# A change to a kernel

A Trainium2 kernel in Tile. Each change is traced through the code before it is run; then its result is given, and at the end why.

## The inputs

From the reference program:

~~~python
D_MODEL = 1024
BATCH = 1
SEQ = 1024
DEPTH = 1
DEC_BATCH = 8
DEC_SEQ = 8
PAST_LEN = 4096
PAGE_SIZE = 128
HEAD_DIM = 64
ATTN_W = D_MODEL // 2
CONV_W = D_MODEL // 4
POOL_W = D_MODEL - ATTN_W - CONV_W
MIX_W = ATTN_W + CONV_W + POOL_W
N_Q_HEADS = ATTN_W // HEAD_DIM
N_KV_HEADS = 2
Q_PER_KV = N_Q_HEADS // N_KV_HEADS
KV_W = N_KV_HEADS * HEAD_DIM
N_BRANCH = 3
CONV_HEADS = CONV_W // HEAD_DIM
CONV_K = 3
CONV_BUF = CONV_K - 1
POOL_WINDOWS = (2, 4, 8, 16)
POOL_GROUPS = len(POOL_WINDOWS)
POOL_GW = POOL_W // POOL_GROUPS
POOL_BUF = max(POOL_WINDOWS) - 1
CMP_BLOCK = 32
CMP_STRIDE = 16
SLC_BLOCK = 64
N_SLC = 16
WINDOW = 512
SLC_QBLOCK = 64
WIN_QBLOCK = 128
FFN_HIDDEN = -(-(8 * D_MODEL) // (3 * 256)) * 256
IN_WIDTHS = (ATTN_W,) + (KV_W,) * 6 + (N_Q_HEADS * N_BRANCH,) + (CONV_W,) * 3 + (POOL_W,)
IN_W = sum(IN_WIDTHS)
IN_SPLITS = tuple(np.cumsum(IN_WIDTHS)[:-1].tolist())
EPS = 1e-6
NEG = -1e30
FORCE = 1e4
ATTN_SCALE = HEAD_DIM ** -0.5
~~~

The reference program's inputs, by name, type and shape:

~~~text
x_prompt: float32 [1, 1024, 1024]
x_sample: float32 [8, 8, 1024]
cache_nsa_kv: float32 [1, 320, 128, 4, 2, 64]
state_win_kv: float32 [1, 8, 512, 2, 2, 64]
state_conv: float32 [1, 8, 2, 256]
state_pool: float32 [1, 8, 15, 256]
page_table: int32 [8, 32]
c_prompt: float32 [1, 1024]
c_sample: float32 [8, 1024]
norm_mix: float32 [1, 1024]
norm_ffn: float32 [1, 1024]
w_ada: float32 [1, 1024, 6144]
b_ada: float32 [1, 6144]
w_in: float32 [1, 1024, 2328]
w_out: float32 [1, 1024, 1024]
q_norm: float32 [1, 64]
k_norm: float32 [1, 3, 64]
cmp_pe: float32 [1, 2, 32, 64]
cmp_w1: float32 [1, 2, 2048, 64]
cmp_w2: float32 [1, 2, 64, 64]
conv_w: float32 [1, 3, 256]
conv_bias: float32 [1, 256]
pool_w: float32 [1, 4, 64, 64]
pool_scale: float32 [1, 256]
w_up: float32 [1, 1024, 5632]
w_down: float32 [1, 2816, 1024]
~~~

## The kernel

This version passes the check below. Parts that the changes do not touch are left out, as marked.

~~~python
from contextlib import ExitStack
import concourse.bass as bass
import concourse.tile as tile
from concourse import mybir
from concourse._compat import with_exitstack
F32 = mybir.dt.float32
F32R = mybir.dt.float32r
BF16 = mybir.dt.bfloat16
I32 = mybir.dt.int32
AF = mybir.ActivationFunctionType
OP = mybir.AluOpType
AX = mybir.AxisListType
PSUM = bass.MemoryType.PSUM
DRAM = bass.MemoryType.DRAM
P = 128
D = 1024
KT = D // P
SEQ = 1024
# ... lines 19 to 22 left out
CHUNKS = [(0, 384), (384, 384), (768, 320)]
HALF = 272
# ... lines 25 to 36 left out
NEG = -1e30
# ... lines 38 to 43 left out
ORDER = ["q0", "q1", "q2", "q3", "ks", "kw", "kc", "vc", "cg0", "ch0", "bg0", "cg1", "ch1", "bg1", "p0", "p1"]
# ... lines 45 to 55 left out
class Kernel:
# ... lines 57 to 62 left out
    def use(self, eng, cost, ready=0.0, table=None):
        if table is not None and table != self.table:
            self.table = table
            cost += 1.3
        self.t[eng] = max(self.t[eng], ready) + cost
        return self.t[eng]
# ... lines 69 to 83 left out
    def hold(self, test):
        n = 0
        while not test():
            n += 1
            assert n < 100000
            yield self.t["pe"] + 0.25
# ... lines 90 to 140 left out
    def split(self, hi, lo, src, n, ready=0.0, eng="dve"):
        self.last_hi = self.nc.scalar.activation(hi, src, AF.Copy)
        r = self.use("act", 0.09 + n * 0.00084, ready)
        return self.combine(lo, src, hi.bitcast(F32), OP.subtract, n, r, eng)
# ... lines 145 to 153 left out
    def pool(self, name, side="right", **kw):
        return self.tc.tile_pool(name=name, bufs=1, side=side, reuse_waits="tile", **kw)
    def constants(self):
# ... lines 157 to 164 left out
        self.pt = c.tile([1, NB * PAGES], I32, name="pt")
# ... lines 166 to 169 left out
        nc.gpsimd.affine_select(out=ident, in_=ident, compare_op=OP.not_equal, fill=1.0, base=0,
                                pattern=[[-1, P]], channel_multiplier=1)
# ... lines 172 to 183 left out
    def constants2(self):
# ... lines 185 to 190 left out
        nc.vector.tensor_scalar(self.qgain, qg, 0.125, None, op0=OP.mult)
# ... lines 192 to 197 left out
    def pool_counts(self):
        nc, c = self.nc, self.c
        with self.pool("ctmp") as tp:
            self.pcnt = c.tile([P, 2, 16], F32, name="pcnt")
            pc = tp.tile([P, 16], F32, name="pc")
            nc.gpsimd.iota(pc, pattern=[[1, 16]], base=1, channel_multiplier=0, allow_small_or_imprecise_dtypes=True)
            pm = tp.tile([P, 2, 16], F32, name="pm")
            for k, wd in enumerate((2, 4, 8, 16)):
                h = slice(64 * (k % 2), 64 * (k % 2) + 64)
                nc.vector.tensor_scalar(pm[h, k // 2], pc[h], float(wd), None, op0=OP.min)
            nc.vector.reciprocal(self.pcnt, pm)
    def masks(self, c):
        nc = self.nc
        with self.pool("ctmp") as tp:
            z = tp.tile([P, P], F32, name="z")
            nc.gpsimd.memset(z, 0.0)
            def mask(out, n, pattern, base, cm, op):
                m = tp.tile([P, P], F32, name="m", bufs=3)
                nc.gpsimd.affine_select(out=m[:, :n], in_=z[:, :n], compare_op=op, fill=NEG, base=base,
                                        pattern=pattern, channel_multiplier=cm)
# ... lines 218 to 220 left out
            mask(self.m_slc[:, SEQ - P:], P, [[-1, P]], 0, 1, OP.is_ge)
# ... lines 222 to 225 left out
            self.m_cmp = c.tile([P, 63], BF16, name="m_cmp")
            nc.gpsimd.memset(self.m_cmp, 0.0)
            mask(self.m_cmp[:, 55:], 8, [[-16, 8]], -15, 1, OP.is_ge)
            self.rowok = c.tile([P, 1], F32, name="rowok")
            nc.gpsimd.memset(self.rowok, 1.0)
            nc.gpsimd.affine_select(out=self.rowok, in_=self.rowok, compare_op=OP.is_ge, fill=0.0, base=-31,
# ... lines 232 to 285 stand in the diff
        nc.scalar.dma_start(ct, self.i["cT"])
        self.sc = self.c.tile([P, KT, 32], F32, name="sc")
        nc.scalar.activation(self.sc, ct, AF.Silu)
    def ada_rounds(self, pool, rs, bufs, eng, tag):
        nc = self.nc
        steps = [(r, kq) for r in rs for kq in range(4)]
# ... lines 292 to 306 left out
        for i, (r, kq) in enumerate(steps):
# ... lines 308 to 332 left out
            if r == 1:
                nc.vector.scalar_tensor_tensor(self.s1, self.mod[:, r], 1.0,
                                               self.norm1[:, :, None].to_broadcast([P, KT, 9]), op0=OP.add, op1=OP.mult)
# ... lines 336 to 344 left out
    def norm_load(self, c, x):
        c0, n = CHUNKS[c]
        self.x_load = self.nc.sync.dma_start(x, self.i["xT"][:, :, c0:c0 + n])
        return x, self.use("dma", n * 4096 / 380e3, self.t["pe"]) + 2.0
    def norm_scale(self, pool, c, rs, x, r, tag="b"):
        nc = self.nc
        n = CHUNKS[c][1]
        yield r
        yield from self.hold(lambda: c < 2 or 1 in self.rs)
# ... lines 354 to 373 left out
    def modulate(self, c, x, hi, lo, at):
        nc = self.nc
        c0, n = CHUNKS[c]
        s, sh = self.s1, self.mod[:, 0]
        yield from self.hold(lambda: c in self.rs and 1 in self.ada_at)
# ... lines 379 to 381 left out
        if np_ < n:
            r3 = lambda a: a.rearrange("p k (b t) -> p k b t", t=NT)
            v = x[:, :, np_:n]
            nc.vector.tensor_tensor(v, v, rs[:, None, np_:n].to_broadcast([P, KT, n - np_]), op=OP.mult)
            nc.vector.tensor_tensor(r3(v), r3(v), s[:, :, 1:9][:, :, :, None].to_broadcast([P, KT, NB, NT]), op=OP.mult)
            self.use("dve", 1.3)
        for k in range(KT):
            t = x[:, k, :np_]
            nc.vector.scalar_tensor_tensor(t, t, s[:, k, 0:1], rs[:, :np_], op0=OP.mult, op1=OP.mult)
            self.use("dve", n * 0.00107 + 0.15)
        yield from self.hold(lambda: 0 in self.ada_at and (c == 0 or c - 1 in self.h_done))
        yield self.ada_at[0] - 0.3
        for k in range(KT):
            t = x[:, k, :np_]
            hk, lk = hi[:, k, :np_], lo[:, k, :np_]
# ... lines 397 to 402 left out
        if np_ < n:
            nc.vector.tensor_tensor(r3(v), r3(v), sh[:, :, 1:9][:, :, :, None].to_broadcast([P, KT, NB, NT]), op=OP.add)
            r = self.use("dve", 0.7)
            hk, lk = hi[:, :, np_:n], lo[:, :, np_:n]
# ... lines 407 to 437 left out
        return self.stream.tile([P, 8, 256], F32, name="stream", bufs=3)
    def gather(self, dst, name, b, p0, n, share=0):
        nc = self.nc
        E = mybir.EngineType
        for eng, et, a, m in ((nc.sync, E.SP, 0, n - share), (nc.gpsimd, E.Pool, n - share, share)):
            if m:
                _, regs = nc.values_load_multi_w_load_instructions(
                    self.pt[0:1, b * PAGES + p0 + a:b * PAGES + p0 + a + m], engines=[et], min_val=0,
                    max_val=NPOOL - 1, skip_runtime_bounds_check_because="page tables hold page numbers of the pool")
# ... lines 447 to 454 left out
    def compress(self, pool, batches, ahead):
        nc = self.nc
        last = batches[-1] * 4 + 3 + ahead
        yield from self.hold(lambda: self.tok_last)
        if self.w1 is None:
            yield from self.compress_setup(pool)
        for b in batches:
            yield from self.hold(lambda: self.post_free)
# ... lines 463 to 488 left out
    def compress_evac(self, uv, vt, pre, half, n=16):
        nc = self.nc
        src = uv.rearrange("p v (n g c) -> p v g n c", g=2, c=8)
        dst = slice(half * 16, half * 16 + n)
# ... lines 493 to 502 left out
    def compress_prompt(self, pool):
        nc = self.nc
        yield from self.hold(lambda: self.cmp_done == EARLY)
# ... lines 506 to 514 left out
        yield from self.hold(lambda: self.post_free)
# ... lines 516 to 525 left out
    def compress_post(self, pool, b, vt, pre, r, w=256):
# ... lines 527 to 537 left out
        for kv in range(2):
            s = slice(64 * kv, 64 * kv + 64)
# ... lines 540 to 570 left out
        nc.vector.scalar_tensor_tensor(key, f(ko), self.kgain[:, 0:1], f(sq), op0=OP.mult, op1=OP.mult)
# ... lines 572 to 574 left out
        else:
            nc.gpsimd.dma_start(self.cmp_d[b], kv)
            self.cmp_done = b + 1
    def weights(self, pool, srcs, bufs=2, raw_bufs=2, lo_eng="dve"):
# ... lines 579 to 587 left out
        def split():
            i = st["s"]
            if i < len(srcs):
# ... lines 591 to 593 left out
                hi = pool.tile([P, D], F32R, name="w_hi", bufs=bufs)
                lo = pool.tile([P, D], F32R, name="w_lo", bufs=bufs)
                r = self.split(hi, lo, t, D, at, lo_eng)
                v = lambda a: a.rearrange("p (k m) -> p k m", m=P)
                st["hl"][i] = (v(hi), v(lo), r)
# ... lines 599 to 617 left out
    def token_part(self, pool, h):
        nc = self.nc
        hi = pool.tile([P, KT, 280], F32R, name="wt_hi")
        lo = pool.tile([P, KT, 280], F32R, name="wt_lo")
        yield from self.hold(lambda: self.wt_raw)
        for half, (raw, at) in enumerate(self.wt_raw):
            s = slice(half * 4, half * 4 + 4)
            yield at
            r = self.split(hi[:, s], lo[:, s], raw, 1120, at, "pool")
        yield r
        for j in range(9):
            c0 = j * P if j < 8 else T - P
            ch = next(k for k, (a, n) in enumerate(CHUNKS) if a <= c0 and c0 + P <= a + n)
            yield from self.hold(lambda: ch in self.h_done)
            yield max(self.h_at[ch])
            s = slice(c0 - CHUNKS[ch][0], c0 - CHUNKS[ch][0] + P)
            acc = self.bank()
            for k in range(KT):
                last = self.mm3(acc[:, :280], (h[ch][0][:, k, s], h[ch][1][:, k, s]), (hi[:, k], lo[:, k]),
# ... lines 637 to 646 left out
    def head_norm(self, pool, out, acc, n, gain, tag="b", done=None):
        nc = self.nc
        with self.tc.high_priority(offset=AHEAD):
# ... lines 650 to 653 left out
        with self.tc.high_priority(offset=AHEAD):
# ... lines 655 to 659 left out
            self.last_scale = nc.vector.scalar_tensor_tensor(out, acc, gain, sq[:, :n], op0=OP.mult, op1=OP.mult)
# ... lines 661 to 664 left out
    def conv_steps(self, pool, j):
# ... lines 666 to 673 left out
        def cg(ch, acc):
            c0, n = CHUNKS[ch]
# ... lines 676 to 678 left out
        def ch_(ch, acc):
            c0, n = CHUNKS[ch]
            np_ = min(n, SEQ - c0)
            nc.vector.tensor_tensor(u[:, 2 + c0:2 + c0 + np_], acc[:, :np_], cgs[ch][:, :np_], op=OP.mult)
            y = ys[ch] = pool.tile([P, 384], F32, name="cy", bufs=3)
            parts = [(y[:, :np_], lambda k: u[:, c0 + k:c0 + k + np_])]
            if np_ < n:
                nc.vector.tensor_tensor(us[:, :, 2:], r(acc, np_, n), r(cgs[ch], np_, n), op=OP.mult)
                parts.append((r(y, np_, n), lambda k: us[:, :, k:k + NT]))
            for yy, uu in parts:
                nc.vector.tensor_scalar(yy, uu(0), wj[:, 0:1], self.convb[:, j:j + 1], op0=OP.mult, op1=OP.add)
                for k in (1, 2):
                    nc.vector.scalar_tensor_tensor(yy, uu(k), wj[:, k:k + 1], yy, op0=OP.mult, op1=OP.add)
# ... lines 692 to 695 left out
        def bg(ch, acc):
            c0, n = CHUNKS[ch]
            nc.vector.tensor_tensor(ys[ch][:, :n], ys[ch][:, :n], acc, op=OP.mult)
# ... lines 699 to 701 left out
    def pooling_steps(self, pool, j):
# ... lines 703 to 705 left out
        for g in range(2):
            s = slice(64 * g, 64 * g + 64)
# ... lines 708 to 714 left out
        def step(ch, acc):
            c0, n = CHUNKS[ch]
# ... lines 717 to 723 left out
        def finish(r):
# ... lines 725 to 732 left out
            full = slice(0, P)
            double(s, e, 1, full)
            if j == 0:
                double(s2, s, 2, slice(64, P))
            else:
                double(s2, s, 2, full)
                double(s, s2, 4, full)
                double(s2, s, 8, slice(64, P))
            yield self.t["dve"]
            for g, sg in enumerate((s, s2)):
                r_ = slice(64 * g, 64 * g + 64)
                iw = 1.0 / (2 << (2 * j + g))
                f = pool.tile([P, 16], F32, name="pe_f", bufs=2)
                nc.vector.tensor_tensor(f[r_], sg[r_, 15:31], self.pcnt[r_, j], op=OP.mult)
                nc.vector.tensor_tensor(f[r_], f[r_], e[r_, 15:31], op=OP.subtract)
                nc.vector.scalar_tensor_tensor(e[r_, 15:], sg[r_, 15:], iw, e[r_, 15:], op0=OP.mult, op1=OP.subtract)
                nc.vector.tensor_copy(e[r_, 15:31], f[r_])
            yield self.use("dve", 4.0) + 0.3
            for c0, n in CHUNKS:
# ... lines 752 to 756 left out
                y = pool.tile([P, 384], F32, name="py")
# ... lines 758 to 762 left out
    def input_projection(self, h):
        nc = self.nc
        yield from self.hold(lambda: self.ada_loaded >= 8)
# ... lines 766 to 771 left out
        with self.pool("tok", "left") as tp:
            yield from self.token_part(tp, h)
        yield from self.hold(lambda: self.ahead)
# ... lines 775 to 778 left out
        order = ["kc", "vc", "cg0", "ch0", "bg0", "cg1", "ch1", "bg1", "p0", "ks", "p1", "kw", "q0", "q1", "q2", "q3"]
        self.ada2 = self.pool("ada2", "left")
        self.ada_pool = self.ada2.__enter__()
        with self.pool("z", "left") as z:
            load, split, get = self.weights(z, [self.i["win"][ORDER.index(n)] for n in order], raw_bufs=2, bufs=2)
            def tiles(names, step):
# ... lines 785 to 791 stand in the diff
                        self.z_steps += 1
                        if ch == 0:
                            split()
            def kcv(nm, ch, acc, c0, n):
                self.evac(self.kcv[:, nm == "vc", c0:c0 + n], acc, n)
            def qk(nm, ch, acc, c0, n):
                if nm[0] == "q":
                    out, gain, done = self.q[:, int(nm[1]), c0:c0 + n], self.qgain[:, 0:1], None
                else:
                    j = int(nm == "kw")
# ... lines 802 to 809 left out
            yield from self.hold(lambda: self.formed == 1)
# ... lines 811 to 814 left out
            with self.pool("conv") as cv:
                for j in range(2):
                    st = dict(zip(("cg", "ch", "bg"), self.conv_steps(cv, j)))
                    yield from tiles([n + str(j) for n in ("cg", "ch", "bg")],
                                     lambda nm, ch, acc, c0, n: st[nm[:2]](ch, acc))
            with self.pool("pooling") as pl:
                self.pooled = 0
                for j, names in ((0, ["ks"]), (1, ["kw"])):
                    step = self.pooling_steps(pl, j)
                    yield from tiles(["p" + str(j)], lambda nm, ch, acc, c0, n: step(ch, acc))
                    yield from tiles(names, qk)
                    yield from self.hold(lambda: self.pooled > j)
            with self.pool("pre") as pp:
                self.spawn(0.6, self.up_weights_ahead(pp, 1))
                yield from tiles(["q0", "q1", "q2", "q3"], qk)
                yield from self.hold(lambda: self.formed == 2)
            yield from self.hold(lambda: self.prompt_at and self.heads == 18 and 5 in self.ada_at)
            hn_.__exit__(None, None, None)
        self.ada2.__exit__(None, None, None)
    def first_ahead(self):
        yield from self.hold(lambda: self.front_done)
# ... lines 836 to 838 left out
    def up_weights_ahead(self, pool, j):
# ... lines 840 to 843 left out
        at = self.use("dma", 2.9, self.t["pe"]) + 2.0
        src = self.up_operands(raw[:, 0], raw[:, 1])
        last = None
        for y, x in enumerate(PRODUCTS):
# ... lines 848 to 860 left out
    def late_ada(self):
# ... lines 862 to 875 left out
        for i, (r, k) in enumerate(steps):
# ... lines 877 to 902 left out
            if r == 4:
                nc.vector.scalar_tensor_tensor(self.s2, self.mod[:, 4], 1.0,
                                               self.norm2[:, :, None].to_broadcast([P, KT, 9]), op0=OP.add, op1=OP.mult)
# ... lines 906 to 914 left out
    def prompt_attention(self, pool):
# ... lines 916 to 918 left out
        for u, (j, half, br) in enumerate(units):
            if half == 0 and br == "slc":
                if j:
                    self.query_parts(self.query_pool, j)
            yield from self.hold(lambda: self.v_done >= u - 1)
            yield from self.scores(pool, u, j, half, br)
    def query_parts(self, pool, j):
        self.query_pool = pool
        self.qs = [pool.tile([P, 4, P], F32R, name=x, bufs=2) for x in ("qh", "ql")]
        self.split(*self.qs, self.q[:, :, j * P:(j + 1) * P], 512)
    def scores(self, pool, u, j, half, br):
# ... lines 930 to 935 left out
        if br == "slc":
            kj, off = 0, (0 if j < 7 else 64)
            seg = [(1, 64 - off, ns)] + ([(0, 0, nc_)] if j < 7 else [])
            lo, hi, mask, m0 = off, 64 + ns, self.m_slc, SEQ - ns - 64
        else:
            kj, off = 1, 64 + w0
            seg = [(2, 0, nw)] + ([(0, nw, nc_)] if j == 7 else [])
            lo, hi = 64 + w0, 64 + ns
            mask, m0 = (self.m_edge, -64 - w0) if j >= 4 else (self.m_slc, SEQ - ns - 64)
        cut = [lo, hi] if hi - lo <= 512 else [lo, lo + (hi - lo + 127) // 128 * 64, hi]
# ... lines 946 to 956 left out
        Pt = pool.tile([P, 4, SEQ], F32, name="P", bufs=2)
        ready = 0.0
        K = self.K[kj]
        for hl in range(2):
# ... lines 961 to 963 left out
            for x, (pieces, parts) in enumerate(banks):
# ... lines 965 to 967 left out
                def score(g, a, p0, n, z):
                    s = slice(64 * g, 64 * g + 64)
# ... lines 970 to 983 left out
            for y, (b, col, n) in enumerate(seg):
# ... lines 985 to 990 left out
                if b == 0 and j == 0:
                    nc.vector.tensor_tensor(sy[:, :, 2:3], sy[:, :, 2:3], self.rowok[:, :, None].to_broadcast([P, 2, 1]), op=OP.mult)
                gate = self.gates[:, j].rearrange("p (g c) -> p g c", g=2)[:, :, 3 * r + b:3 * r + b + 1]
                nc.vector.tensor_tensor(sy[:, :, 3:4], sy[:, :, 2:3], gate, op=OP.mult)
                td = self.use("dve", 0.15, ta + 0.1)
                for g in range(2):
# ... lines 997 to 1002 stand in the diff
        nc = self.nc
        w0 = max(0, j - 4)
        tiles = []
        for (b, col, n) in seg:
            if b == 0:
                tiles.append((col, n, [self.vcp[0:n, 64 * g:64 * g + 64] for g in range(2)]))
# ... lines 1009 to 1014 left out
        yield from self.hold(lambda: self.v_done == u)
# ... lines 1016 to 1020 left out
        def pv():
            pt, _, some = q.pop(0)
            self.together([lambda x=x, n=n, v=v, col=col, g=g: self.mm(
                A[64 * g:64 * g + 64, 0:256], v[g], pt[:n, x, 2 * g:2 * g + 2],
                br == "slc" and col == tiles[0][0], br == "win" and col == last)
                for x, (col, n, v) in enumerate(some) for g in range(2)])
        full = [v for v in tiles if v[1] == P]
        for some in [full[x:x + 2] for x in range(0, len(full), 2)] + [[v] for v in tiles if v[1] < P]:
# ... lines 1029 to 1062 left out
    def sample_setup(self, pool):
# ... lines 1064 to 1066 left out
        for g in range(2):
            s = slice(64 * g, 64 * g + 64)
# ... lines 1069 to 1074 left out
    def rows(self, b2):
        return slice(64 * b2, 64 * b2 + 64)
    def sample_select(self, pool, p, st):
        nc = self.nc
        part = pool.tile([P, 12, P], F32, name="part", bufs=2)
        nm = pool.tile([P, 12], F32, name="nm", bufs=2)
# ... lines 1081 to 1087 stand in the diff
            kv.append(t)
        yield self.use("dma", 1.5, self.t["pe"]) + 2.5
        S = yield from self.bank_of("S")
        S2 = yield from self.bank_of("S")
        for b2 in range(2):
            self.mm(S[self.rows(b2), 0:256], self.qb[:, 2 * p + b2], kv[b2][:, :, 0:P], True, True)
        for b2 in range(2):
            self.mm(S2[self.rows(b2), 0:128], self.qb[:, 2 * p + b2], self.kn.rearrange("p j t -> p (j t)"), True, True)
        m0 = pool.tile([P, 2], F32, name="m0", bufs=2)
        nc.vector.tensor_reduce(m0[:, 0:1], S[:, 0:NCMP], axis=AX.X, op=OP.max, negate=True)
        pc = pool.tile([P, 257], F32, name="pc")
# ... lines 1099 to 1102 left out
        for j, x in enumerate((8, 10)):
            nc.vector.tensor_tensor_reduce(out=sn[:, j], in0=S2[:, 64 * j:64 * j + 64], in1=self.m_new[:, p],
                                           scale=-1.0, scalar=3e38, op0=OP.add, op1=OP.min, accum_out=nm[:, x:x + 1])
        for j, x in enumerate((8, 10)):
            nc.scalar.activation(sn[:, j], sn[:, j], AF.Exp, scale=-1.0, bias=nm[:, x:x + 1], accum_out=den[:, x:x + 1])
        nc.vector.reciprocal(m0[:, 1:2], m0[:, 1:2])
        nc.vector.tensor_scalar(pc[:, 1:256], pc[:, 1:256], m0[:, 1:2], None, op0=OP.mult)
# ... lines 1110 to 1118 left out
        self.mm(g[:, 0:24], self.sel[:, p], self.gates[:, 8], True, True)
        self.mm(g[:, 32:96], self.rsum, i4, True, True)
        ga = pool.tile([P, 3, 8], F32, name="ga", bufs=2)
        sc = pool.tile([P, 65], F32, name="scr", bufs=2)
        nc.vector.memset(sc, FORCE)
        nc.vector.tensor_copy(sc[:, 1:63], g[:, 33:95])
        nc.vector.tensor_tensor(ga, g[:, 0:24].rearrange("p (h b) -> p b h", b=3),
                                self.hind[:, None, :].to_broadcast([P, 3, 8]), op=OP.mult)
# ... lines 1127 to 1133 left out
        nc.vector.tensor_scalar(bias, sc, 0.0, NEG, op0=OP.is_ge, op1=OP.mult)
# ... lines 1135 to 1152 left out
        for b2 in range(2):
            r = self.rows(b2)
            for h in range(2):
                n = P if h == 0 else NCMP - P
                self.mm(o[r, 0:P], ct[:n, h, r], kv[b2][:n, h, P:2 * P], h == 0, h == 1)
        nc.scalar.activation(part[:, 11], o[:, 0:P], AF.Copy)
        self.give("a", self.use("act", 0.2, self.t["pe"]))
        o = yield from self.bank_of("S")
        for j in range(2):
            for b2 in range(2):
                r = self.rows(b2)
# ... lines 1164 to 1169 stand in the diff
            self.stream_left = False
        while self.unit_free and self.unit_next < 36:
            src = self.unit_free.pop(0)
            t = self.stream_tile() if src == "stream" else pool.tile([P, 8, 256], F32, name="unit", bufs=2)
            self.loads[self.unit_next] = self.sample_fetch(self.unit_next, t) + (src,)
            self.unit_next += 1
    def sample_fetch(self, u, kv):
        p, x = divmod(u, 9)
        if x < 8:
            for b2 in range(2):
                at = self.gather(kv[:, 4 * b2:4 * b2 + 4], "cacheB", 2 * p + b2, 4 * x, 4)
# ... lines 1181 to 1185 left out
    def sample_attention(self, pool):
# ... lines 1187 to 1194 left out
        for u in range(36):
            p, x = divmod(u, 9)
            st = sts[p]
            if x == 0 and p < 3:
                if p > 0:
                    yield from self.hold(lambda: self.combined >= p)
                self.spawn(1, self.sample_select(pool, p + 1, sts[p + 1]))
            yield from self.hold(lambda: "at" in st and u in self.loads and self.u_done >= u - 1)
# ... lines 1203 to 1205 left out
            for b2 in range(2):
                self.mm(S[self.rows(b2), 0:512], self.qb[:, 2 * p + b2], kv[:, b2, :, 0:P], True, True)
# ... lines 1208 to 1210 left out
            if x < 8:
                i1 = st["bias"][:, 8 * x:8 * x + 8][:, :, None].to_broadcast([P, 8, 64])
                nc.vector.tensor_tensor_reduce(out=v(e), in0=v(S[:, 0:512]), in1=i1, scale=-1.0, scalar=3e38,
                                               op0=OP.add, op1=OP.min, accum_out=st["nm"][:, nx:nx + 1])
            else:
                nc.vector.tensor_tensor_reduce(out=e, in0=S[:, 0:512], in1=self.m_win, scale=-1.0, scalar=3e38,
                                               op0=OP.add, op1=OP.min, accum_out=st["nm"][:, nx:nx + 1])
            t = self.use("dve", 0.63, self.t["pe"] + 0.1)
            self.give("S", t)
            nc.scalar.activation(e, e, AF.Exp, scale=-1.0, bias=st["nm"][:, nx:nx + 1],
# ... lines 1221 to 1224 left out
    def sample_values(self, pool, u, st, kv, e, nx, ready, src):
# ... lines 1226 to 1234 left out
        for t in range(4):
            for b2 in range(2):
                self.mm(o[self.rows(b2), 0:P], pt[:, t * P + 64 * b2:t * P + 64 * b2 + 64], kv[:, b2, t, P:2 * P],
# ... lines 1238 to 1242 left out
        if u % 9 == 8:
            yield from self.hold(lambda: self.u_done >= u + 1)
            yield from self.sample_combine(pool, st, u // 9)
    def sample_combine(self, pool, st, p):
        nc = self.nc
        nm, den, part, gr = st["nm"], st["den"], st["part"], st["gr"]
# ... lines 1249 to 1252 left out
        for x, (a, b) in enumerate(br):
            nc.vector.tensor_reduce(ds_[:, x:x + 1], nm[:, a:b], axis=AX.X, op=OP.min)
        for x, (a, b) in enumerate(br):
            nc.scalar.activation(w[:, a:b], nm[:, a:b], AF.Exp, scale=-1.0, bias=ds_[:, x:x + 1])
        nc.vector.tensor_tensor(dd[:, 0:11], w[:, 0:11], den[:, 0:11], op=OP.mult)
        for x, (a, b) in enumerate(br):
            nc.vector.tensor_reduce(ds_[:, 2 + x:3 + x], dd[:, a:b], axis=AX.X, op=OP.add)
        nc.vector.reciprocal(ds_[:, 2:4], ds_[:, 2:4])
        nc.vector.tensor_tensor(ds_[:, 2:4], ds_[:, 2:4], gr[:, 1:3], op=OP.mult)
        for x, (a, b) in enumerate(br):
            nc.vector.tensor_scalar(w[:, a:b], w[:, a:b], ds_[:, 2 + x:3 + x], None, op0=OP.mult)
        o = pool.tile([P, P], F32, name="co", bufs=2) if p < 3 else self.co
        nc.vector.tensor_scalar(o, part[:, 11], gr[:, 0:1], None, op0=OP.mult)
        for c in range(11) if p < 3 else (8, 10, 0, 1, 2, 3, 4, 5, 6, 7, 9):
            nc.vector.scalar_tensor_tensor(o, part[:, c], w[:, c:c + 1], o, op0=OP.mult, op1=OP.add)
# ... lines 1268 to 1274 left out
    def sample_store(self, p, tr, o, mo):
        nc = self.nc
        self.tr(tr[:, 0:P], o)
        for g in range(2):
            s = slice(64 * g, 64 * g + 64)
            nc.vector.tensor_copy(
                mo[s].rearrange("p r b t -> p b r t"),
                tr[s, 0:P].rearrange("p (b g r t) -> p g b r t", b=2, g=2, r=4)[:, g])
        self.use("dve", 0.4, self.t["pe"])
        (nc.sync if p < 3 else nc.gpsimd).dma_start(self.mix_d[:, 0:4, SEQ + 16 * p:SEQ + 16 * p + 16],
                                                    mo.rearrange("p r b t -> p r (b t)"))
# ... lines 1286 to 1304 stand in the diff
    def first_mix(self):
        yield from self.hold(lambda: self.cmp_done == NB and self.v_done >= 14)
        self.mix0 = []
        for k in range(0, KT, 2):
            t = self.pair()
            self.nc.sync.dma_start(t, self.mix_d[:, k:k + 2, 0:HALF])
            self.mix0.append((0, k, t, self.use("dma", 0.8, self.t["pe"]) + 2.2))
    def residual(self, out, acc, m, c0, n, gate, x, pool):
        nc = self.nc
        np_ = min(n, SEQ - c0)
        nc.vector.scalar_tensor_tensor(out[:, :np_], acc[:, :np_], gate[:, m, 0:1], x[:, :np_], op0=OP.mult, op1=OP.add)
        if np_ < n:
            r = lambda a: a[:, np_:n].rearrange("p (b t) -> p b t", t=NT)
            tmp = pool.tile([P, NB, NT], F32, name="r_t", bufs=2)
            nc.vector.tensor_tensor(tmp, r(acc), gate[:, m, 1:9][:, :, None].to_broadcast([P, NB, NT]), op=OP.mult)
            nc.vector.tensor_tensor(r(out), r(x), tmp, op=OP.add)
        return self.use("dve", 0.13 + np_ * 0.00104 + (0.27 if np_ < n else 0), self.t["pe"] + 0.1)
    def pair(self, x=None):
        if x is None:
            x, self.pairs = self.pairs % 4, self.pairs + 1
        return self.base.tile([P, 2, HALF], F32, name=f"pair{x}")
# ... lines 1326 to 1329 left out
    def piece(self, pool, src, ready, eng="dve", names=("w_hi", "w_lo"), bufs=9):
        hi = pool.tile([P, 512], F32R, name=names[0], bufs=bufs)
        lo = pool.tile([P, 512], F32R, name=names[1], bufs=bufs)
        v = (lambda a: a) if len(src.shape) == 2 else self.halves
        r = self.split(v(hi), v(lo), src, 512, ready, eng)
        return hi, lo, r
# ... lines 1336 to 1339 left out
    def output_projection(self, wp, pool, nt, x1, opened):
# ... lines 1341 to 1364 left out
        def mix(n=1):
            for _ in range(n):
                c, k0, t, at = mx.pop(0)
                for k in range(2):
                    hi = pool.tile([P, HALF], F32R, name="mh", bufs=17)
                    lo = pool.tile([P, HALF], F32R, name="ml", bufs=17)
                    r = self.split(hi, lo, t[:, k], HALF, at)
                    parts[c, k0 + k] = (hi, lo, r)
# ... lines 1373 to 1419 left out
    def late_norm(self, nt, ch, x1, ss, ready):
        nc = self.nc
        c0, n = QUARTERS[ch]
        np_ = min(n, SEQ - c0)
        yield ready
        yield from self.hold(lambda: ch < 2 or self.products >= 3 * (ch - 2) + 1)
# ... lines 1426 to 1434 left out
        for x in range(KT):
            k = x // 2 + x % 2 * 4
            t = x1["at"](ch, k)
            nc.vector.tensor_tensor(t, t, rs, op=OP.mult)
            r = self.use("dve", n * 0.00107 + 0.06)
            if np_ < n:
                v = t[:, np_:n].rearrange("p (b t) -> p b t", t=NT)
                nc.vector.tensor_tensor(v, v, s[:, k, 1:9][:, :, None].to_broadcast([P, NB, NT]), op=OP.mult)
# ... lines 1443 to 1449 left out
    def operands(self, pool, nt, p, i, x1, H):
        if p:
            hi, lo = [pool.tile([P, 7, HALF], F32R, name=f"b_{x}{i}") for x in ("hi", "lo")]
            hi, lo = [[a[:, y] for y in range(7)] for a in (hi, lo)]
        else:
            if i == 0:
                self.first = [[pool.tile([P, 4, HALF], F32R, name=f"b_{x}{y}") for x in ("hi", "lo")] for y in range(7)]
            hi, lo = [[self.first[y][x][:, i] for y in range(7)] for x in range(2)]
        at = [self.h2_at[2 * p + c, i + 4 * h] for h in range(2) for c in range(2)]
# ... lines 1459 to 1463 left out
        H[p, i] = (hi, lo)
        for y, x in enumerate(PRODUCTS):
# ... lines 1466 to 1469 left out
            self.op_at[p] = self.split(hi[y], lo[y], t, HALF, r)
# ... lines 1471 to 1478 left out
    def unit_weights(self, wp, n, raw, out):
# ... lines 1480 to 1482 left out
        if isinstance(raw[n], int):
            for y in range(7):
                parts = [wp.tile([P, 512], F32R, name=nm, bufs=9) for nm in ("w_hi", "w_lo")]
# ... lines 1486 to 1499 left out
    def up(self, fp, j, p, W, H, step):
# ... lines 1501 to 1504 left out
        for y, x in enumerate(PRODUCTS):
# ... lines 1506 to 1536 left out
            elif x == 7:
# ... lines 1538 to 1542 left out
                dve(g[:, 0], s0, b, OP.mult)
                self.use("dve", 0.35, r)
            elif x == 6:
                dve(v, acc, v, OP.add)
                r = self.use("dve", 0.35, r)
                nc.gpsimd.tensor_tensor(g[:, 1], s1, v, op=OP.mult)
# ... lines 1549 to 1587 left out
    def ffn(self, wp, fp, H, state, ahead):
# ... lines 1589 to 1606 left out
        yield from self.hold(lambda: state["p0"])
        for n, (j, ps) in enumerate(runs):
# ... lines 1609 to 1611 left out
            for z, p in enumerate(ps):
                if p:
                    yield from self.hold(lambda: state["p1"])
# ... lines 1615 to 1635 left out
    def down_weights(self, group, h, pool, names, bufs, out):
# ... lines 1637 to 1639 left out
        R, at = [], 0.0
# ... lines 1641 to 1656 left out
        for x in (1, 2, 6, 5, 4, 7, 3):
            t, r = {1: (A11, at), 2: (A12, at), 4: (A22, at), 6: (s2, r2)}.get(x, None) or ((s1, r1) if x == 5 else (s3, r3) if x == 7 else (s2, r2))
            hi = pool().tile([P, 512], F32R, name=names[0], bufs=bufs)
            lo = pool().tile([P, 512], F32R, name=names[1], bufs=bufs)
            r = self.split(view(hi), view(lo), t, n, r)
            out[x] = (hi, lo)
# ... lines 1663 to 1690 left out
    def down_gate(self, out, acc, m, c):
        nc = self.nc
        n = min(HALF, SEQ - c * HALF)
        self.last_gate = nc.vector.scalar_tensor_tensor(out[:, :n], acc[:, :n], self.mod[:, 5, m, 0:1], out[:, :n],
                                                        op0=OP.mult, op1=OP.add)
# ... lines 1696 to 1706 left out
    def down_plan(self):
        groups = [(slice(g[0], g[-1] + 1, max(1, g[-1] - g[0])), len(g)) for g in DOWN]
        W, G, plan = {}, {}, []
        tok = [(ks, q, e, p, x) for e, (ks, q) in enumerate(groups) for p in range(2) for x in DOWN_PRODUCTS]
# ... lines 1711 to 1737 left out
    def down_run(self, d, dp):
# ... lines 1739 to 1754 left out
        slot = 0
        last = len(groups) - 1
        def done(m, c):
            t = x2[c][:, m]
            if c == 3:
                v = t[:, n3:].rearrange("p (b t) -> p b t", t=NT)
                nc.vector.tensor_tensor(v, v, self.mod[:, 5, m, 1:9][:, :, None].to_broadcast([P, NB, NT]), op=OP.mult)
# ... lines 1762 to 1764 left out
        for e, (_, q) in enumerate(groups):
            for h in range(2):
                for p in range(2):
# ... lines 1768 to 1771 left out
                    for x in DOWN_PRODUCTS:
                        for i in range(2):
# ... lines 1774 to 1779 left out
                            for z in range(q):
                                s = slice(256 * z + P * i, 256 * z + P * i + P)
# ... lines 1782 to 1816 left out
    def tail(self):
# ... lines 1818 to 1843 left out
        def first_pair():
            yield from self.hold(lambda: self.n2_done >= 2)
# ... lines 1846 to 1855 left out
        def second_pair():
            yield from self.hold(lambda: self.n2_done >= 4 and state["p0"])
# ... lines 1858 to 1875 left out
        def down_first():
            plan = d[3]
            while plan and plan[0][0] <= 0:
                n = next((n for n, v in enumerate(plan) if v[1][0] == "w" or self.d_tok), None)
# ... lines 1880 to 1894 left out
    def front(self, h):
# ... lines 1896 to 1903 left out
        with self.pool("norm") as np_:
            with self.pool("ada") as ap:
                self.ada_setup(ap)
                begin(np_, 0, lambda: np_.tile([P, KT, CHUNKS[0][1]], F32, name="x0"))
                ada = self.ada_rounds(ap, (1, 0), 16, nc.sync, "b")
                t = next(ada)
                x1 = self.kv.rearrange("p v t -> p (v t)")[:, 0:KT * CHUNKS[1][1]]
# ... lines 1911 to 1916 left out
            with self.pool("norm2") as n2:
                with self.tc.issue_after(self.ada_load.ins):
                    begin(n2, 2, lambda: n2.tile([P, KT, CHUNKS[2][1]], F32, name="x2"))
                self.x_loaded = True
                yield from self.hold(lambda: len(self.h_done) == 3)
        self.front_done = True
    def build(self):
        nc = self.nc
        self.ada_at = {}
        self.h_at = [[0.0] * KT for _ in CHUNKS]
# ... lines 1927 to 1932 stand in the diff
        self.raw = {}
        self.octets = self.z_steps = 0
        self.h_done = set()
        self.cmp_done = self.heads = self.v_done = self.u_done = 0
        self.ada_done = self.x_loaded = self.front_done = False
        self.ahead = None
# ... lines 1939 to 1942 left out
        self.base = self.ctx.enter_context(self.pool("base", "left"))
        self.pairs = 0
        self.co = self.base.tile([P, P], F32, name="co3")
        self.smo = self.base.tile([P, 4, 2, NT], F32, name="smo3")
        st_ = self.pool("stream", "left")
        self.stream = st_.__enter__()
# ... lines 1949 to 1955 left out
        hp_ = self.pool("h")
        hp = hp_.__enter__()
        h = [(hp.tile([P, KT, n], F32R, name=f"h_hi{c}"), hp.tile([P, KT, n], F32R, name=f"h_lo{c}"))
             for c, (_, n) in enumerate(CHUNKS)]
        self.mix_d = self.dram.tile([P, 8, T], F32, name="mix_d")
        self.w_d = self.dram.tile([AHEAD_W, P, 7, 2, 512], F32, name="w_d")
# ... lines 1962 to 1967 stand in the diff
        self.run((1, self.front(h)), (1, self.input_projection(h)), (early, self.compress(cp, range(EARLY), 1)))
        hp_.__exit__(None, None, None)
        self.psum_phase("ps_s", {"S": 6, "a": 2})
        self.cmp_tags = ("S", "a")
        with self.pool("att", "left") as ap:
            self.K = [[ap.tile([P, 64 + SEQ], F32R, name=f"k{x}{j}") for x in "hl"] for j in range(2)]
# ... lines 1974 to 1993 left out
def layout(inp):
# ... lines 1995 to 2012 left out
    tiles = [np.concatenate([hq[r], hq[4 + r]], 1) for r in range(4)]
    kc, vc, ks, vs, kw, vw = [w[:, 512 + P * k:512 + P * k + P] for k in range(6)]
    gates = w[:, 1280:1304]
    bg, cg, ch, pi = [w[:, 1304 + 256 * k:1560 + 256 * k] for k in range(4)]
    tiles += [ks, kw, kc, vc]
    for j in range(2):
        s = slice(P * j, P * j + P)
# ... lines 2020 to 2102 left out
~~~

## The check

Each version is built for the chip and then run in the instruction-level simulator with its race detector on. The run must end, and the outputs must be finite and agree with the reference within bounds. A version can fail by a data race, a semaphore race, a deadlock, NaN or inf, wrong values, a read of memory that it has not written, or a refusal by the build. The simulator fills memory that was never written with NaN and refuses most reads of bytes that still belong to an earlier tile. Tile gives a tile its slot at its first write; tiles of one tag take their slots in the order in which the code first writes them, while other ready work may be reordered; a deadlock over slots is found when the kernel is built.

## Change 1, to the kernel above

~~~diff
--- before.py
+++ after.py
@@ -232,54 +232,54 @@
                                     pattern=[[0, 1]], channel_multiplier=1)
     def constants3(self, c):
         nc = self.nc
-        with self.pool("ctmp") as tp:
-            ti = tp.tile([P, 1], I32, name="ti")
-            nc.gpsimd.iota(ti, pattern=[[0, 1]], base=0, channel_multiplier=1)
-            t7 = tp.tile([P, 1], I32, name="t7")
-            nc.vector.tensor_scalar(t7, ti, 7, None, op0=OP.bitwise_and)
-            tv = tp.tile([P, 1], F32, name="tv")
-            nc.vector.tensor_copy(tv, t7)
-            di = tp.tile([P, P], I32, name="di")
-            nc.gpsimd.iota(di, pattern=[[1, P]], base=P, channel_multiplier=-1)
-            d7 = tp.tile([P, P], I32, name="d7")
-            nc.vector.tensor_scalar(d7, di, 7, None, op0=OP.bitwise_and)
-            eq = tp.tile([P, P], F32, name="eq")
-            nc.vector.tensor_scalar(eq, d7, 0.0, None, op0=OP.is_equal)
-            self.rsum = c.tile([P, P], F32, name="rsum")
-            nc.gpsimd.memset(self.rsum, 0.0)
-            for q in range(4):
-                s = slice(32 * q, 32 * q + 32)
-                nc.vector.tensor_copy(self.rsum[s, s], eq[s, s])
-            a = tp.tile([P, 4, 64], F32, name="a")
-            for b2 in range(2):
-                nc.gpsimd.iota(a[64 * b2:64 * b2 + 64], pattern=[[-16, 4], [1, 64]], base=-8 * b2,
-                               channel_multiplier=0, allow_small_or_imprecise_dtypes=True)
-            ge = tp.tile([P, 4, 64], F32, name="ge")
-            nc.vector.tensor_scalar(ge, a, 0.0, None, op0=OP.is_ge)
-            ok = tp.tile([P, 4, 64], F32, name="ok")
-            nc.vector.scalar_tensor_tensor(ok, a, tv[:, 0:1], ge, op0=OP.is_le, op1=OP.mult)
-            self.m_new = c.tile([P, 4, 64], F32, name="m_new")
-            nc.vector.tensor_scalar(self.m_new, ok, -1.0, 1e30, op0=OP.add, op1=OP.mult)
-            w = tp.tile([P, 8], F32, name="w")
-            nc.gpsimd.iota(w, pattern=[[1, 8]], base=0, channel_multiplier=0, allow_small_or_imprecise_dtypes=True)
-            self.m_win = c.tile([P, 512], BF16, name="m_win")
-            nc.gpsimd.memset(self.m_win, 0.0)
-            nc.vector.tensor_scalar(self.m_win[:, 0:8], w, tv[:, 0:1], NEG, op0=OP.is_le, op1=OP.mult)
-            self.sel = c.tile([P, 4, P], F32, name="sel")
-            si = tp.tile([P, 4, 2, 8, 8], F32, name="si")
-            for p in range(4):
-                nc.gpsimd.iota(si[:, p], pattern=[[-8, 2], [0, 8], [-1, 8]], base=-64 - 16 * p,
-                               channel_multiplier=1, allow_small_or_imprecise_dtypes=True)
-            nc.vector.tensor_scalar(self.sel.rearrange("a p r -> a (p r)"), si.rearrange("a p b g t -> a (p b g t)"),
-                                    0.0, None, op0=OP.is_equal)
-            hi = tp.tile([P, 8], F32, name="hi")
-            for b2 in range(2):
-                nc.gpsimd.iota(hi[64 * b2:64 * b2 + 64], pattern=[[-8, 8]], base=0, channel_multiplier=1,
-                               allow_small_or_imprecise_dtypes=True)
-            hg = tp.tile([P, 8], F32, name="hg")
-            nc.vector.tensor_scalar(hg, hi, 0.0, None, op0=OP.is_ge)
-            self.hind = c.tile([P, 8], F32, name="hind")
-            nc.vector.scalar_tensor_tensor(self.hind, hi, 7.0, hg, op0=OP.is_le, op1=OP.mult)
+        tp = c
+        ti = tp.tile([P, 1], I32, name="ti")
+        nc.gpsimd.iota(ti, pattern=[[0, 1]], base=0, channel_multiplier=1)
+        t7 = tp.tile([P, 1], I32, name="t7")
+        nc.vector.tensor_scalar(t7, ti, 7, None, op0=OP.bitwise_and)
+        tv = tp.tile([P, 1], F32, name="tv")
+        nc.vector.tensor_copy(tv, t7)
+        di = tp.tile([P, P], I32, name="di")
+        nc.gpsimd.iota(di, pattern=[[1, P]], base=P, channel_multiplier=-1)
+        d7 = tp.tile([P, P], I32, name="d7")
+        nc.vector.tensor_scalar(d7, di, 7, None, op0=OP.bitwise_and)
+        eq = tp.tile([P, P], F32, name="eq")
+        nc.vector.tensor_scalar(eq, d7, 0.0, None, op0=OP.is_equal)
+        self.rsum = c.tile([P, P], F32, name="rsum")
+        nc.gpsimd.memset(self.rsum, 0.0)
+        for q in range(4):
+            s = slice(32 * q, 32 * q + 32)
+            nc.vector.tensor_copy(self.rsum[s, s], eq[s, s])
+        a = tp.tile([P, 4, 64], F32, name="a")
+        for b2 in range(2):
+            nc.gpsimd.iota(a[64 * b2:64 * b2 + 64], pattern=[[-16, 4], [1, 64]], base=-8 * b2,
+                           channel_multiplier=0, allow_small_or_imprecise_dtypes=True)
+        ge = tp.tile([P, 4, 64], F32, name="ge")
+        nc.vector.tensor_scalar(ge, a, 0.0, None, op0=OP.is_ge)
+        ok = tp.tile([P, 4, 64], F32, name="ok")
+        nc.vector.scalar_tensor_tensor(ok, a, tv[:, 0:1], ge, op0=OP.is_le, op1=OP.mult)
+        self.m_new = c.tile([P, 4, 64], F32, name="m_new")
+        nc.vector.tensor_scalar(self.m_new, ok, -1.0, 1e30, op0=OP.add, op1=OP.mult)
+        w = tp.tile([P, 8], F32, name="w")
+        nc.gpsimd.iota(w, pattern=[[1, 8]], base=0, channel_multiplier=0, allow_small_or_imprecise_dtypes=True)
+        self.m_win = c.tile([P, 512], BF16, name="m_win")
+        nc.gpsimd.memset(self.m_win, 0.0)
+        nc.vector.tensor_scalar(self.m_win[:, 0:8], w, tv[:, 0:1], NEG, op0=OP.is_le, op1=OP.mult)
+        self.sel = c.tile([P, 4, P], F32, name="sel")
+        si = tp.tile([P, 4, 2, 8, 8], F32, name="si")
+        for p in range(4):
+            nc.gpsimd.iota(si[:, p], pattern=[[-8, 2], [0, 8], [-1, 8]], base=-64 - 16 * p,
+                           channel_multiplier=1, allow_small_or_imprecise_dtypes=True)
+        nc.vector.tensor_scalar(self.sel.rearrange("a p r -> a (p r)"), si.rearrange("a p b g t -> a (p b g t)"),
+                                0.0, None, op0=OP.is_equal)
+        hi = tp.tile([P, 8], F32, name="hi")
+        for b2 in range(2):
+            nc.gpsimd.iota(hi[64 * b2:64 * b2 + 64], pattern=[[-8, 8]], base=0, channel_multiplier=1,
+                           allow_small_or_imprecise_dtypes=True)
+        hg = tp.tile([P, 8], F32, name="hg")
+        nc.vector.tensor_scalar(hg, hi, 0.0, None, op0=OP.is_ge)
+        self.hind = c.tile([P, 8], F32, name="hind")
+        nc.vector.scalar_tensor_tensor(self.hind, hi, 7.0, hg, op0=OP.is_le, op1=OP.mult)
     def ada_setup(self, pool):
         nc = self.nc
         ct = pool.tile([P, KT, 32], F32, name="ct")
@@ -785,7 +785,8 @@
                 for nm in names:
                     w = get()
                     load()
-                    for ch, (c0, n) in enumerate(CHUNKS):
+                    for ch in (2, 0, 1) if nm == "q3" else range(3):
+                        c0, n = CHUNKS[ch]
                         yield max(w[2], max(self.h_at[ch]))
                         acc = self.project(w, h, ch, n)
                         step(nm, ch, acc, c0, n)
@@ -997,6 +998,7 @@
                     Ps = Pt[:, 2 * g + hl, col:col + n]
                     nc.gpsimd.tensor_scalar(Ps, Ps, sy[:, g, 3:4], 0.0, op0=OP.mult, op1=OP.add)
                     ready = self.use("pool", 0.24 + n * 0.00084, td + 0.1)
+            self.scored = True
             yield 0.0
         self.spawn(0, self.values(pool, u, j, half, br, Pt, seg, ready + 0.1))
     def values(self, pool, u, j, half, br, Pt, seg, ready):
@@ -1081,7 +1083,7 @@
         den = pool.tile([P, 12], F32, name="den", bufs=2)
         st.update(part=part, nm=nm, den=den)
         kv = []
-        yield from self.hold(lambda: self.cmp_done >= 2 * p + 2)
+        yield from self.hold(lambda: self.cmp_done >= 2 * p + 2 and self.selected == p)
         for b2 in range(2):
             t = pool.tile([P, 2, 256], F32, name="kvc", bufs=2)
             nc.sync.dma_start(t, self.cmp_d[2 * p + b2])
@@ -1164,6 +1166,7 @@
                 self.mm(o[r, j * P:(j + 1) * P], ct[64:128, 2 + j, r], self.vt[64:128, 8, j * P:(j + 1) * P], True, True)
         nc.vector.tensor_copy(part[:, 8:11:2], o[:, 0:256].rearrange("p (h c) -> p h c", h=2))
         self.give("S", self.use("dve", 0.35, self.t["pe"]))
+        self.selected += 1
     def sample_load(self, pool):
         if self.cmp_done == NB and self.stream_left:
             self.unit_free += ["stream"] * 3
@@ -1286,19 +1289,22 @@
     def attention(self, ap, kp_, opened):
         self.masks(ap)
         self.use("dve", 1.0)
+        self.query_parts(ap, 0)
         yield from self.key_stacks()
-        self.query_parts(ap, 0)
         with self.tc.issue_after(self.last_scale.ins):
-            self.constants3(ap)
             self.sample_setup(ap)
-        self.use("dve", 5.0)
         kp_.__exit__(None, None, None)
         pp = opened.enter_context(self.pool("prompt"))
         self.spawn(lambda: 1.8 + self.v_done / 32, self.prompt_attention(pp))
+        yield from self.hold(lambda: self.scored)
+        self.constants3(ap)
+        self.use("dve", 3.2)
+        self.constants_done = True
     def sample(self, opened, cp, batches):
         share = lambda: 1.9 + 0.4 * (self.cmp_done - EARLY) / (NB - EARLY)
         self.spawn(share, self.compress(cp, batches, 0))
         sp = opened.enter_context(self.pool("samp", "left"))
+        yield from self.hold(lambda: self.constants_done)
         yield self.t["dve"]
         self.spawn(lambda: 2 + 1.1 * self.u_done / 36, self.sample_attention(sp))
         self.spawn(1.95, self.first_mix())
@@ -1927,6 +1933,7 @@
         self.s_free = [0.0, 0.0]
         self.stacks_at = self.prompt_at = None
         self.combined = 0
+        self.scored = self.constants_done = False
         self.n2_done = 0
         self.psum_phase("ps_a", {"S": 2, "b": 6})
         self.cmp_tags = ("b", "b")
@@ -1962,6 +1969,7 @@
         self.formed = 0
         self.w1 = None
         self.post_free = True
+        self.selected = 0
         self.constants2()
         self.pool_counts()
         early = lambda: 0.9 if self.octets * 30 < EARLY * 4 * self.z_steps else 2
~~~

### Trace

1. The hunks, in the diff's order.
 - `constants3`: the scratch pool "ctmp" goes and `tp = c`. Thirteen scratch tiles (ti, t7, tv, di, d7, eq, a, ge, ok, w, si, hi, hg) now live in the pool passed in, with the operations unchanged.
 - `tiles`: for "q3" the chunk order becomes 2, 0, 1.
 - `scores`: sets `self.scored = True` before `yield 0.0`.
 - `sample_select`: a hold on `self.selected == p` at the start, and `self.selected += 1` at the end.
 - `attention`: `query_parts` moves before `key_stacks`, and `constants3` moves after the spawn of `prompt_attention` and a hold.
 - `sample`: a hold on `constants_done`.
 - `build`: initial values of `scored`, `constants_done` and `selected`.

2. Operands of `constants3`. The iotas and memsets run on GpSimd into SBUF tiles, and the compares run on VectorE over SBUF. No operand moved to PSUM. Slices such as `a[64 * b2:64 * b2 + 64]` and `self.rsum[s, s]` at partitions 0, 32, 64, 96 are the same. Every scratch tile is written before its reader: `ti` by iota, `t7` from `ti`, `tv` from `t7`, `ge` from `a`, `ok` from `a`, `tv`, `ge`. `eq` is whole before its four blocks are copied. `si[:, p]` is filled for p = 0..3 before the one read. `a` and `hi` are filled for partitions 0..63 and 64..127.

3. Do the new tags collide inside `ap`? Printed tags there are "kh0", "kl0", "kh1", "kl1", "qh", "ql", those of the masks, such as "m_cmp" and "rowok", and the five that `constants3` already made there, "rsum", "m_new", "m_win", "sel" and "hind". The masks' scratch "z" and "m" sits in its own ctmp. None equals the thirteen names. Each new tag is written as one tile, so no second tile waits for its slot. The names in `sample_setup` are left out.

4. Space. Per partition the scratch is 4 + 4 + 4 for ti, t7, tv, 1536 for di, d7, eq, 3072 for a, ge, ok, 32 for w, 2048 for si, and 64 for hi and hg. That is 6764 bytes, about 6.7 KiB, kept as long as "att" on the left side. In exchange the right side loses a ctmp of that size above `kp_`. The total of the attention phase cannot be formed, as `key_stacks`, much of `scores` and the samp pool are left out. This stays a risk without a printed sum against it.

5. May tiles be added to `ap` after "samp" has been opened above it on the left? `first_mix` calls `self.pair()`, which makes `self.base.tile(..., name=f"pair{x}")`; base is below both stream and att, and `first_mix` is spawned from `sample` after samp is entered. Its comments in code, `self.pairs = 0` at start, set the counter from which `self.pair()` takes these names. Late tiles in a lower left pool are thus an accepted form, and likely so are the late tags that `ap` gets.

6. Chunk order for q3. Trips are ch = 2 (c0 768, n 320), ch = 0 (0, 384), ch = 1 (384, 384). `step` writes `self.q[:, 3, c0:c0+n]`, which are disjoint ranges whose union is 0..1087. `done` is None for a q tile, so no key work hangs on chunk order. Is `split()` still called once per name? `if ch == 0` holds once, now on the second trip. q3 is last in `order`, so the weights it consumes were split during q2; the guard `if i < len(srcs)` covers the end. `z_steps` still counts three. The number of heads, 18 = six names × three chunks, is unchanged. The conv and pooling callbacks, which need ascending chunks, never see this order.

7. `query_parts(ap, 0)` earlier. It reads `self.q[:, :, 0:128]`. All q writes are traced before the attention phase, because `input_projection` only ends after `self.heads == 18`. It writes qh and ql, two bufs each, in `ap`, and sets `self.qs`, which `scores` reads later. Could the key stacks need a slot it took? They use K tiles with other tags. The split is a ScalarE copy and a subtract, ordered on `q` by Tile. It replaces `self.last_hi`; whether `key_stacks` reads that is in left-out lines. `last_scale`, used by `issue_after`, is not touched by `split`.

8. `scored`. Tasks are generators; `attention` spawns `prompt_attention(pp)` and then holds. Unit 0 has u = 0, and `self.v_done >= u - 1` is 0 >= -1, true. `scores` then runs hl = 0, reaches `self.scored = True`, and yields. Does anything before that need `constants3`? Printed reads are K, qs, `m_slc`, `m_edge`, `rowok` and `gates`; none is made there. The flag stays true for later units, so the hold in `attention` ends, and `constants_done` follows. No cycle appears: unit 0 does not wait on the sample side.

9. Who reads the five constants, and when? `rsum`, `sel`, `hind` and `m_new` are read in `sample_select`, and `m_win` in `sample_attention`. Both descend from `self.spawn(..., self.sample_attention(sp))`, which is after the new hold. `compress` is spawned before the hold, but it already ran for the early batches in the front phase, before any `constants3`, so it cannot depend on these. Could `sample_setup(ap)`, now before them, read them? Its full body is left out; the printed part loops over head halves, and `sel`, the table that picks gates, is applied in `sample_select` itself. The printed lines show no read.

10. Instruction order of the late constants. GpSimd iotas now stand among the prompt's `nc.gpsimd.tensor_scalar(Ps, ...)`, and the VectorE readers wait on them. The Trainium skill warns that consecutive Pool instructions do not form a barrier between Q7 cores, and that a read of partitions another core wrote needs a wait. Here a Pool instruction that reads a constant would matter; the iotas and memsets read no SBUF tensor, and VectorE is the only consumer within the function. Tile derives those waits from the tile accesses. The old code's edge to `last_scale` only steered issue order.

11. `issue_after` dropped for `constants3`: the removed ctmp carried a wait for its reused memory and its release; the tiles now have slots of their own with nothing following in them. `kp_.__exit__` comes before `pp` as earlier, so the right stack still unwinds in order.

12. `selected`. Initially 0. select(0) passes once `cmp_done >= 2`. At u = 0 select(1) is spawned and holds for `selected == 1`. Unit 0 waits for "at" in `sts[0]`, which select(0) supplies without select(1). select(0) finishes, giving 1. At u = 9, after `combined >= 1`, select(2) is spawned and needs 2, given by select(1), which unit 9 already needed in part. At u = 18 select(3) needs 3, from select(2). Exact equality is safe since only the next select may increment. The held select owns no bank and has written none of its tiles, so it blocks nobody.

13. Initial values: `selected` is set before the first run, and `scored` and `constants_done` beside `combined`, all before the lambdas read them.

14. Weighing. The riskiest new access is the sample's read of late constants, closed by the `constants_done` hold ahead of the spawn. What remains open is the 6.7 KiB that stays in att and the hidden `sample_setup`. Neither is shown to fail, so the forecast is a pass, with a refusal for space as the main alternative.

Verdict before the run: it passes the check (chance of passing: 77 in 100).

### Result

The version passed the check.

## Why change 1 passed

A near version deadlocked:

~~~text
DeadlockException: Deadlock detected!
Tile kvc_4153 (needed by I-4154, InstDMACopy from kernel.py::1089) is waiting for a slot of tag 'kvc' (without tag= or offset=, a tile's tag is its name) of pool 'samp' (bufs=2); all of that tag's slots are held by kvc_3936, kvc_3938.
Tile pc_4385 (needed by I-4386, InstMemset from kernel.py::1101) is waiting for a slot of tag 'pc' (without tag= or offset=, a tile's tag is its name) of pool 'samp' (bufs=1); all of that tag's slots are held by pc_4362.
[cut]
~~~

From that version to this one:

~~~diff
--- before.py
+++ after.py
@@ -1084,5 +1084,5 @@
         st.update(part=part, nm=nm, den=den)
         kv = []
-        yield from self.hold(lambda: self.cmp_done >= 2 * p + 2)
+        yield from self.hold(lambda: self.cmp_done >= 2 * p + 2 and self.selected == p)
         for b2 in range(2):
             t = pool.tile([P, 2, 256], F32, name="kvc", bufs=2)
@@ -1167,4 +1167,5 @@
         nc.vector.tensor_copy(part[:, 8:11:2], o[:, 0:256].rearrange("p (h c) -> p h c", h=2))
         self.give("S", self.use("dve", 0.35, self.t["pe"]))
+        self.selected += 1
     def sample_load(self, pool):
         if self.cmp_done == NB and self.stream_left:
@@ -1969,4 +1970,5 @@
         self.w1 = None
         self.post_free = True
+        self.selected = 0
         self.constants2()
         self.pool_counts()
~~~

`sample_select` for pair p takes both slots of "kvc" (`bufs=2`, one tile per b2) and the single slot of "pc". It reads kv again in later value matmuls, `kv[b2][:n, h, P:2 * P]`, well after pc. At u = 0 `sample_attention` spawns the next select, so two selects can be alive at once. `self.selected == p` with the final `self.selected += 1` keeps the next one from writing any tile before the earlier one has emitted all its code.

The near version lacks exactly these lines. There kvc_4153 waits for kvc_3936 and kvc_3938, and pc_4385 waits for pc_4362. Likely the later select wrote its pc first (pc_4362), whose scores need kvc_4153, while the earlier select holds both kvc tiles until matmuls that need its own pc_4385. The message does not name the pairs. The rule, from the slot rule under "The check" and the message: the tiles of one tag are served in code order, so two tags taken in opposite orders by two coroutines form a cycle when all slots of each tag are held until work that needs the other.

The kernel before the change has no such hold either and passed; no printed line orders the selects there, so likely only the pacing did. The late constants have their own hold, `self.constants_done`. Nothing of the near version reaches a chip.

The trace in hindsight. The forecast was right. Step 12 decided it but only in part: it showed that the new hold cannot itself stall, and never looked at "kvc" with `bufs=2` or "pc" with `bufs=1`, the slots it protects. Step 14 named the late constants as the riskiest access instead.

False: step 4, "about 6.7 KiB" (repeated in step 14): 6764 bytes is about 6.6 KiB. Step 5, "Its comments in code, `self.pairs = 0`": that is an assignment, and no comment is printed.

Steps 4, 7 and 9 rested on left-out lines: the space total, `key_stacks` and `sample_setup`. The pass settles in the build and simulator that the space suffices, that late tiles in `ap` are accepted, and that nothing reads the constants too early.

To carry over. When a change shifts when coroutines that share small-`bufs` tags may run, list the tags each one holds and until which read, and find the line that stops two of them from first writing those tags in opposite orders. A hold that looks redundant may be that line.
